# A change to a kernel

A Trainium2 kernel in Tile. Each change is traced through the code before it is run; then its result is given, and at the end why.

## The inputs

From the reference program:

~~~python
D_MODEL = 1024
BATCH = 1
SEQ = 512
DEPTH = 2
EXPAND = 2
D_INNER = EXPAND * D_MODEL
D_POOL = D_INNER // 2
D_SB = D_INNER - D_POOL
POOL_WINDOWS = (2, 4, 8, 16)
N_POOL_GROUPS = len(POOL_WINDOWS)
POOL_GROUP = D_POOL // N_POOL_GROUPS
SB_HEAD_DIM = 64
SB_HEADS = D_SB // SB_HEAD_DIM
SB_BLOCK = 128
CONV_WIDTH = 3
D_CONV = D_INNER
D_IN_EVEN = D_POOL + 3 * D_SB + D_INNER
D_IN_ODD = 3 * D_CONV + D_INNER
N_EVEN = (DEPTH + 1) // 2
N_ODD = DEPTH // 2
EPS = 1e-6
kernel_name = "hybrid_pool_stickbreak_shortconv_adaln"
_drawn_inputs = setup_inputs
def setup_inputs(seed: int = 0) -> dict:
    key = jax.random.key(seed)
    ks = jax.random.split(key, 16)
    f32 = jnp.float32
    D = D_MODEL
    nrm = lambda k, shp, sc: jax.random.normal(k, shp, f32) * sc
    return {
        "x": nrm(ks[0], (BATCH, SEQ, D), 1.0),
        "c": nrm(ks[1], (BATCH, D), 1.0),
        "norm_g": 1.0 + nrm(ks[2], (DEPTH, D), 0.02),
        "ada_w": nrm(ks[3], (DEPTH, D, 3 * D), 0.1 * D ** -0.5),
        "ada_b": nrm(ks[4], (DEPTH, 3 * D), 0.01),
        "even_w_in": nrm(ks[5], (N_EVEN, D, D_IN_EVEN), D ** -0.5),
        "pool_w": nrm(ks[6], (N_EVEN, N_POOL_GROUPS, POOL_GROUP, POOL_GROUP), POOL_GROUP ** -0.5),
        "pool_scale": 1.0 + nrm(ks[7], (N_EVEN, D_POOL), 0.02),
        "even_w_out": nrm(ks[8], (N_EVEN, D_INNER, D), D_INNER ** -0.5),
        "odd_w_in": nrm(ks[9], (N_ODD, D, D_IN_ODD), D ** -0.5),
        "conv_w": nrm(ks[10], (N_ODD, CONV_WIDTH, D_CONV), CONV_WIDTH ** -0.5),
        "conv_b": nrm(ks[11], (N_ODD, D_CONV), 0.01),
        "odd_w_out": nrm(ks[12], (N_ODD, D_INNER, D), D_INNER ** -0.5),
        "final_g": 1.0 + nrm(ks[13], (D,), 0.02),
    }
def setup_inputs(seed=0):
    import zlib
    import numpy as np
    out = dict(_drawn_inputs(seed))
    spreads = {}
    factors = {'ada_b': 2.971, 'pool_scale': 19.607, 'conv_b': 25.831, 'final_g': 7.533}
    for name, (base, spread) in spreads.items():
        noise = np.random.default_rng([zlib.crc32(name.encode()), seed]).standard_normal(out[name].shape)
        drawn = base * np.exp(spread * noise) if base else spread * noise
        out[name] = __import__('jax').numpy.asarray(drawn.astype(out[name].dtype))
    for name, factor in factors.items():
        out[name] = (out[name] * factor).astype(out[name].dtype)
    return out
~~~

## The kernel

This version passes the check below. Parts that the changes do not touch are left out, as marked.

~~~python
from contextlib import ExitStack
import concourse.bass as bass
import concourse.tile as tile
from concourse import mybir
from concourse.masks import make_identity
F32 = mybir.dt.float32
F32R = mybir.dt.float32r
AF = mybir.ActivationFunctionType
ALU = mybir.AluOpType
PSUM = bass.MemoryType.PSUM
PE = mybir.EngineType.PE
ACT = mybir.EngineType.Activation
DVE = mybir.EngineType.DVE
POOL = mybir.EngineType.Pool
SP = mybir.EngineType.SP
P = 128
S = 512
D = 1024
KT = D // P
EPS = 1e-6
WINDOWS = (2, 4, 8, 16)
PAD = 16
C_G = 0
C_B = 16
C_PS = 64
C_CW = 72
C_CB = 120
C_FG = 136
C_INV = 144
N_CST = 160
class Trunk:
    def __init__(self, ctx, tc, io):
        self.tc, self.nc, self.io = tc, tc.nc, io
        pool = lambda name, bufs, **kw: ctx.enter_context(tc.tile_pool(name=name, bufs=bufs, **kw))
        self.c1 = pool("c1", 1)
        self.wp = pool("wp", 2)
        self.yp = pool("yp", 9)
        self.ap = pool("ap", 1)
        self.tp = pool("tp", 2)
        self.pm = pool("pm", 3, space=PSUM)
        self.pz = pool("pz", 5, space=PSUM)
        self.units = []
        self.loaded = 0
        self.split_done = 0
        self.used = 0
    def t512(self, tag, n=S, bufs=2):
        return self.tp.tile([P, n], F32, tag=tag, name=tag, bufs=bufs)
    def hilo(self, hi, lo, src, eng=None, ordered=False):
        a = self.nc.scalar.copy(out=hi, in_=src)
        b = (eng or self.nc.vector).tensor_tensor(out=lo, in0=src, in1=hi.bitcast(F32), op=ALU.subtract)
        if ordered:
            self.tc.keep_in_program_order(a)
            self.tc.keep_in_program_order(b)
    def add_unit(self, src, cols=1024, lo_eng=None):
        self.units.append(dict(src=src, cols=cols, lo_eng=lo_eng, dst=None))
        return len(self.units) - 1
    def load_upto(self, n):
        while self.loaded < min(n, len(self.units)):
            u = self.units[self.loaded]
            u["raw"] = self.wp.tile([P, 1024], F32, tag="raw", name="raw", bufs=3)
            self.nc.sync.dma_start(u["raw"][:, : u["cols"]], u["src"])
            self.loaded += 1
    def split_upto(self, n, ordered=False):
        while self.split_done < min(n, len(self.units)):
            self.load_upto(self.split_done + 1)
            u = self.units[self.split_done]
            c = u["cols"]
            if u["dst"] is None:
                hi = self.wp.tile([P, 1024], F32R, tag="whi", name="whi", bufs=3)
                lo = self.wp.tile([P, 1024], F32R, tag="wlo", name="wlo", bufs=3)
            else:
                hi, lo = u["dst"]
            self.hilo(hi[:, :c], lo[:, :c], u["raw"][:, :c], u["lo_eng"], ordered)
            u["w"] = (hi, lo)
            self.split_done += 1
    def next_unit(self, ahead=2):
        i = self.used
        self.split_upto(i + 1)
        self.load_upto(i + 3)
        self.split_upto(i + 1 + ahead)
        self.load_upto(i + 4)
        self.used += 1
        return self.units[i]["w"]
    def ada_load(self, layer, part, kt, early=None):
        if early is not None:
            raw = early[:, (2 * kt + part) % 4]
        else:
            raw = self.wp.tile([P, 1024], F32, tag="araw", name="araw", bufs=3)
        self.nc.sync.dma_start(raw, self.io["ada"][layer, part * KT + kt])
        return raw
    def ada_dot(self, layer, part, kt, raw, ordered=False):
        nc = self.nc
        col = self.adacol(layer, part, kt)
        b = C_B + layer * 24 + part * KT + kt
        ins = nc.vector.tensor_tensor_reduce(
            raw, raw, self.cbc, 1.0, self.cst[:, b : b + 1], ALU.mult, ALU.add, col
        )
        if ordered:
            self.tc.keep_in_program_order(ins)
        if part == 1:
            nc.vector.scalar_tensor_tensor(
                col, col, 1.0, self.cst[:, C_G + layer * 8 + kt : C_G + layer * 8 + kt + 1], ALU.add, ALU.mult
            )
        elif part == 2:
            nc.vector.tensor_scalar_add(col, col, 1.0)
    def ada_next(self, n):
        for _ in range(min(n, len(self.ada_rest))):
            a = self.ada_rest.pop(0)
            self.ada_dot(*a, self.ada_load(*a), True)
    def adacol(self, layer, part, kt):
        i = layer * 24 + part * KT + kt
        return self.ada[:, i : i + 1]
    def square(self, kt, sl, out=None):
        sq = self.t512("t") if out is None else out
        n = sl.stop - sl.start
        self.nc.scalar.activation(sq[:, :n], self.x[kt][:, sl], AF.Square)
        return sq
    def colsum(self, ps, t, first, last):
        self.nc.tensor.matmul(ps, self.ones, t, start=first, stop=last)
    def rstd(self, ps, rs, sl):
        nc = self.nc
        n = sl.stop - sl.start
        y = rs[:, sl]
        nc.scalar.activation(y, ps, AF.Abs_reciprocal_sqrt, bias=self.eps, scale=1.0 / D)
        v = self.t512("sgp")[:, :n]
        r = self.t512("sgp")[:, :n]
        nc.scalar.activation(r, y, AF.Square)
        if n == S:
            nc.scalar.activation(v, ps, AF.Identity, bias=self.heps, scale=-0.5 / D)
        else:
            nc.vector.tensor_scalar(v, ps, -0.5 / D, -0.5 * EPS, ALU.mult, ALU.add)
        nc.vector.tensor_tensor(out=r, in0=r, in1=v, op=ALU.mult)
        nc.vector.scalar_tensor_tensor(y, r, 1.5, y, ALU.add, ALU.mult)
        return y
    def preload_rsqrt(self, after):
        n = after.shape[0]
        self.nc.scalar.activation(self.junk[:n], after, AF.Abs_reciprocal_sqrt, bias=self.eps[:n], scale=0.0)
    def h_scale(self, layer, kt, rstd, sl):
        t = self.t512("t")[:, : sl.stop - sl.start]
        self.nc.vector.scalar_tensor_tensor(
            t, self.x[kt][:, sl], self.adacol(layer, 1, kt), rstd, ALU.mult, ALU.mult
        )
        return t
    def h_hi(self, layer, kt, t, sl):
        self.nc.scalar.activation(self.hh[kt][:, sl], t, AF.Identity, bias=self.adacol(layer, 0, kt))
    def h_lo(self, layer, kt, t, sl):
        self.nc.vector.scalar_tensor_tensor(
            self.hl[kt][:, sl], t, self.adacol(layer, 0, kt), self.hh[kt][:, sl].bitcast(F32), ALU.add, ALU.subtract
        )
    def make_h(self, layer, kt, rstd, sl):
        t = self.h_scale(layer, kt, rstd, sl)
        self.h_hi(layer, kt, t, sl)
        self.h_lo(layer, kt, t, sl)
    def mm3(self, ps, wh, wl, xh, xl, first, last):
        mm = self.nc.tensor.matmul
        mm(ps, wh, xh, start=first, stop=False)
        mm(ps, wh, xl, start=False, stop=False)
        mm(ps, wl, xh, start=False, stop=last)
    def mtile(self):
        wh, wl = self.next_unit()
        ps = self.pm.tile([P, S], F32, tag="m", name="m")
        for k in range(KT):
            c = slice(k * P, (k + 1) * P)
            self.mm3(ps, wh[:, c], wl[:, c], self.hh[k], self.hl[k], k == 0, k == KT - 1)
        return ps
    def ytile(self):
        return (
            self.yp.tile([P, S], F32R, tag="yh", name="yh"),
            self.yp.tile([P, S], F32R, tag="yl", name="yl"),
        )
    def silu_ps(self, ps, tag):
        sg = self.t512(tag)
        self.nc.scalar.activation(sg, ps, AF.Sigmoid)
        self.nc.vector.tensor_tensor(out=sg, in0=sg, in1=ps, op=ALU.mult)
        return sg
    def out_mm(self, ps, w, ys, ks, sl=slice(0, S), n=8):
        wh, wl = w
        for k in ks:
            c = slice(k * P, (k + 1) * P)
            yh, yl = ys[k]
            self.mm3(ps[:, sl], wh[:, c], wl[:, c], yh[:, sl], yl[:, sl], k == 0, k == n - 1)
    def x_add(self, layer, mt, ps, sl=slice(0, S)):
        x = self.x[mt][:, sl]
        self.nc.vector.scalar_tensor_tensor(x, ps[:, sl], self.adacol(layer, 2, mt), x, ALU.mult, ALU.add)
    def mbank(self):
        return self.pm.tile([P, S], F32, tag="m", name="m")
    def zbank(self):
        return self.pz.tile([P, S], F32, tag="z", name="zb")
    def outproj(self, layer, ys, hook=None):
        for mt in range(8):
            w = self.next_unit()
            ps = self.mbank()
            self.out_mm(ps, w, ys, range(8))
            self.x_add(layer, mt, ps)
            if hook:
                hook(mt)
    def outproj_norm(self, layer, ys, late=None):
        acc = []
        full, ha, hb = slice(0, S), slice(0, 256), slice(256, S)
        def post(mt, ps):
            self.x_add(layer, mt, ps)
            if mt == 0:
                acc.append(self.square(mt, full, self.t512("yt", bufs=1)))
            else:
                sq = self.square(mt, full)
                self.nc.vector.tensor_tensor(out=acc[0], in0=acc[0], in1=sq, op=ALU.add)
        first = 0
        if late:
            w0, w1 = self.next_unit(), self.next_unit(1)
            p0, p1 = self.mbank(), self.mbank()
            early = (0, 1, 4, 5, 6)
            self.out_mm(p0, w0, ys, early)
            late()
            self.out_mm(p1, w1, ys, early)
            for ks in ((2, 3), (7,)):
                self.out_mm(p0, w0, ys, ks)
                self.out_mm(p1, w1, ys, ks)
            post(0, p0)
            post(1, p1)
            first = 2
        for mt in range(first, 6):
            w = self.next_unit()
            ps = self.mbank()
            self.out_mm(ps, w, ys, range(8))
            post(mt, ps)
        w6, w7 = self.next_unit(), self.next_unit(4)
        p6, p7 = self.mbank(), self.mbank()
        rs = self.t512("u", S + PAD, 1)
        acc = acc[0]
        def post6(sl):
            self.x_add(layer, 6, p6, sl)
            sq = self.square(6, sl, self.t512("u0", S + PAD, 1))[:, :256]
            self.nc.vector.tensor_tensor(out=acc[:, sl], in0=acc[:, sl], in1=sq, op=ALU.add)
        def post7(sl):
            self.x_add(layer, 7, p7, sl)
            return self.square(7, sl, self.t512("u1", S + PAD, 1))[:, :256]
        def stats(sl, sq):
            ps = self.zbank()[:, :256]
            self.colsum(ps, acc[:, sl], True, False)
            self.colsum(ps, sq, False, True)
            return self.rstd(ps, rs, sl)
        self.out_mm(p6, w6, ys, range(8), ha)
        post6(ha)
        self.out_mm(p7, w7, ys, range(8), ha)
        sq = post7(ha)
        self.out_mm(p6, w6, ys, range(5), hb)
        ra = stats(ha, sq)
        self.out_mm(p6, w6, ys, range(5, 8), hb)
        post6(hb)
        self.out_mm(p7, w7, ys, range(8), hb)
        sq = post7(hb)
        return ra, lambda: stats(hb, sq)
    def qk_post(self, ps, which):
# ... lines 254 to 256 left out
        if which == "q":
            qe = ap.tile([P, S], F32R, tag="qe", name="qe")
            qo = ap.tile([P, S], F32R, tag="qo", name="qo")
# ... lines 260 to 264 left out
        else:
            ks = []
            for own, oth, s in ((lo_half, hi_half, "e"), (hi_half, lo_half, "o")):
                kh = ap.tile([P, S], F32R, tag="kh" + s, name="kh" + s)
# ... lines 269 to 274 left out
    ZOFF = {3: 0, 2: 512, 0: 896, 1: 1024}
    TOFF = {0: 0, 1: 512, 3: 896, 2: 1024}
    def attn_z(self, par):
# ... lines 278 to 280 left out
        sw = self.ap.tile([P, 1280], F32, tag="s", name="s", bufs=2)
        fw = self.ap.tile([P, 1280], F32, tag="f", name="f", bufs=2)
        for blocks in ((3,), (2, 0), (1,)):
            ps = self.pz.tile([P, S], F32, tag="z", name="z")
# ... lines 285 to 306 left out
    def attn_t(self, sw):
        nc = self.nc
        ah = self.ap.tile([P, 1280], F32R, tag="ah", name="ah")
        al = self.ap.tile([P, 1280], F32R, tag="al", name="al")
        for cols in ((0,), (1, 3), (2,)):
            ps = self.pz.tile([P, S], F32, tag="z", name="z")
# ... lines 313 to 321 left out
    def attn_av(self, head, a):
        vs = self.vs
        ps = self.pm.tile([P, S], F32, tag="m", name="av")
# ... lines 325 to 334 left out
    def av_post(self, par, ps, yt):
        nc = self.nc
        own = slice(0, 64) if par == 0 else slice(64, 128)
        oth = slice(64, 128) if par == 0 else slice(0, 64)
        nc.scalar.copy(out=yt[own], in_=ps[oth])
        nc.vector.tensor_tensor(out=yt[own], in0=ps[own], in1=yt[own], op=ALU.add)
    def v_post(self, ps, tb):
        nc = self.nc
        d = self.vs[:, tb].rearrange("p (g c) -> p g c", c=256)
        sp = ps.rearrange("p (g c) -> p g c", c=128)
        nc.scalar.copy(out=d[:, :, 0:64], in_=sp[:, :, 0:64])
        nc.scalar.copy(out=d[:, :, 192:256], in_=sp[:, :, 64:128])
        nc.vector.tensor_tensor(
            out=d[:, :, 64:128], in0=sp[:, :, 0:64], in1=d[:, :, 0:64].bitcast(F32), op=ALU.subtract
        )
        nc.vector.tensor_tensor(
            out=d[:, :, 128:192], in0=sp[:, :, 64:128], in1=d[:, :, 192:256].bitcast(F32), op=ALU.subtract
        )
    def pool_u(self, ps, j):
        nc = self.nc
        w = WINDOWS[j // 2]
        N = S + PAD
        u = self.t512("u", N, 1)
        nc.gpsimd.memset(u[:, :PAD], 0.0)
        nc.scalar.copy(out=u[:, PAD:], in_=ps)
# ... lines 360 to 375 left out
        ys = []
# ... lines 377 to 391 left out
    def run(self):
        nc, io, tc = self.nc, self.io, self.tc
        c1 = self.c1
        self.crow = self.wp.tile([P, 1024], F32, tag="araw", name="crow", bufs=3)[0:1]
        nc.sync.dma_start(self.crow, io["c"])
        self.x = [c1.tile([P, S], F32, name="x%d" % k) for k in range(KT)]
        for k in range(KT):
            nc.sync.dma_start(self.x[k], io["x"][k])
        self.ident = c1.tile([P, P], F32, name="ident")
        make_identity(nc, self.ident)
        self.ones = c1.tile([P, P], F32, name="ones")
        nc.vector.memset(self.ones, 1.0)
        self.zero = self.ap.tile([P, S], mybir.dt.bfloat16, tag="ah", name="zero")
        nc.gpsimd.memset(self.zero, 0.0)
        self.mask = c1.tile([P, S], mybir.dt.bfloat16, name="mask")
# ... lines 407 to 411 left out
        small = c1.tile([P, 52], F32, name="small")
# ... lines 413 to 415 left out
        self.deps = c1.tile([P, 256], F32, name="deps")
        nc.vector.memset(self.deps, EPS * D / P)
        self.cst = c1.tile([P, N_CST], F32, name="cst")
        self.cbc = c1.tile([P, D], F32, name="cbc")
        self.hh = [c1.tile([P, S], F32R, name="hh%d" % k) for k in range(KT)]
        self.hl = [c1.tile([P, S], F32R, name="hl%d" % k) for k in range(KT)]
# ... lines 422 to 424 left out
    POOLS = (6, 7, 4, 5, 2, 3, 0, 1)
    def plan_l0(self):
        io = self.io
# ... lines 428 to 431 left out
        def m(kind, j):
            self.seq.append((kind, j))
            self.add_unit(io["w0m"][base[kind] + j])
        def pg(g):
            self.seq.append(("pg", g))
            self.add_unit(io["pw"][g], 512)
# ... lines 438 to 457 left out
        for mt in range(8):
            self.add_unit(io["w0o"][mt, 1])
    def start(self):
        nc, io = self.nc, self.io
        full = slice(0, S)
        crow = self.crow
        ha, hb = slice(0, 256), slice(256, S)
        halves = (ha, hb)
        mm = nc.tensor.matmul
        sg = self.ap.tile([P, 1024], F32, tag="s", name="csg", bufs=2)[0:1]
# ... lines 468 to 471 left out
        def warm_up(n):
            for _ in range(n):
                mm(warm, self.zero[:, :P], self.zero, start=True, stop=True)
        warm_up(4)
        ps = [self.zbank()[:, :256] for _ in range(2)]
        for p in ps:
            mm(p, self.ones, self.deps, start=True, stop=False)
        pc = [self.mbank() for _ in range(2)]
# ... lines 480 to 482 left out
        sqs = [self.ap.tile([P, 2, S], F32, tag="sf"[i % 2], name="sq", bufs=2) for i in range(4)]
# ... lines 484 to 497 left out
        ring = self.ap.tile([P, 4, 1024], F32, tag="vs", name="ring")
        raws = {}
        def load(part, k):
            if k < KT:
                raws[part, k] = self.ada_load(0, part, k, ring)
        def dot(part, k):
            if k < KT:
                self.ada_dot(0, part, k, raws[part, k])
# ... lines 506 to 513 left out
        def newton(p, sl):
            y = rstd[:, sl]
            nc.vector.scalar_tensor_tensor(r[:, sl], p, -0.5 / D, y2[:, sl], ALU.mult, ALU.mult)
            nc.vector.scalar_tensor_tensor(y, r[:, sl], 1.5, y, ALU.add, ALU.mult)
        def scale0(sl):
            nc.vector.scalar_tensor_tensor(
                t[:, sl], self.x[0][:, sl], self.adacol(0, 1, 0), rstd[:, sl], ALU.mult, ALU.mult
            )
        for p, sl in zip(ps, halves):
            nc.scalar.activation(rstd[:, sl], p, AF.Abs_reciprocal_sqrt, scale=1.0 / D)
            nc.scalar.activation(y2[:, sl], rstd[:, sl], AF.Square)
        dot(1, 0)
        newton(ps[0], ha)
        dot(0, 0)
        scale0(ha)
        newton(ps[1], hb)
        scale0(hb)
        pv = [self.zbank() for _ in range(4)]
        pq = [self.zbank()] + [self.mbank() for _ in range(3)]
        for k in range(KT):
            self.load_upto(k + 1)
            u = self.units[k]
            whi = self.wp.tile([P, 1024], F32R, tag="whi", name="whi", bufs=3)
            wlo = self.wp.tile([P, 1024], F32R, tag="wlo", name="wlo", bufs=3)
            if k:
                t = self.h_scale(0, k, rstd, full)
                dot(0, k)
                nc.scalar.copy(out=whi, in_=u["raw"])
                self.h_hi(0, k, t, full)
                dot(1, k + 1)
                self.h_lo(0, k, t, full)
            else:
                self.h_hi(0, 0, t[:, ha], ha)
                nc.scalar.copy(out=whi[:, :512], in_=u["raw"][:, :512])
                self.h_hi(0, 0, t[:, hb], hb)
                nc.scalar.copy(out=whi[:, 512:], in_=u["raw"][:, 512:])
                self.h_lo(0, 0, t[:, ha], ha)
                self.h_lo(0, 0, t[:, hb], hb)
            nc.vector.tensor_tensor(out=wlo, in0=u["raw"], in1=whi.bitcast(F32), op=ALU.subtract)
            if k == 0:
                dot(1, 1)
            self.split_done = self.used = k + 1
            load(1, k + 2), load(0, k + 2)
            self.load_upto(k + 3)
            f, l = k == 0, k == KT - 1
            tok = [slice(tb * P, (tb + 1) * P) for tb in range(4)]
            col = [slice(512 + i * P, 512 + (i + 1) * P) for i in range(4)]
            hh, hl = self.hh[k], self.hl[k]
            def product(bank, h, w, n):
                if bank < 4:
                    mm(pv[bank], h[:, tok[bank]], w[:, :512], start=f and n == 0, stop=l and n == 2)
                else:
                    mm(pq[bank - 4], w[:, col[bank - 4]], h, start=f and n == 0, stop=l and n == 2)
            passes = ((hh, whi), (hl, whi), (hh, wlo))
            if l:
                order = (5, 6, 4, 7, 0, 1, 2, 3)
                for bank in order:
                    product(bank, *passes[0], 0)
                for bank in order:
                    product(bank, *passes[1], 1)
                    product(bank, *passes[2], 2)
            else:
                for n, (h, w) in enumerate(passes):
                    for bank in range(8):
                        product(bank, h, w, n)
        nc.scalar.activation(self.junk, self.eps, AF.Sigmoid)
        self.split_upto(KT + 1)
        sgp = self.silu_ps(pq[1], "sgp")
        sga = self.silu_ps(pq[2], "sga")
        self.vs = self.ap.tile([P, 4, 1024], F32R, tag="vs", name="vs")
        self.qk_post(pq[0], "q")
        self.qk_post(pq[3], "k")
        for tb in range(4):
            self.v_post(pv[tb], tb)
        return sga, sgp
    def layer0(self):
        nc, io = self.nc, self.io
        self.plan_l0()
        self.plan_l1()
        self.kl = {}
        for e, z in (("e", slice(64, P)), ("o", slice(0, 64))):
            self.kl[e] = self.ap.tile([P, S], F32R, tag="kl" + e, name="kl" + e)
            nc.vector.memset(self.kl[e][z].bitcast(F32), 0.0)
        with self.tc.manual_schedule(engines={ACT, DVE, POOL}):
            sga0, sgp0 = self.start()
        sga = {0: sga0}
        self.ada_rest = [(0, 2, k) for k in range(KT)] + [(1, pt, k) for pt in range(3) for k in range(KT)]
        ya, yp, pin, sgp = {}, {}, {}, {self.POOLS[0]: sgp0}
        st = {}
        def tr(p, par):
            st["a"] = self.attn_t(st.pop(("s", p, par)))
        def av(p, par):
            if par == 0:
                st["yt"] = self.t512("yt", bufs=1)
            aps = self.attn_av(2 * p + par, st["a"])
            self.av_post(par, aps, st["yt"])
            if par == 1:
                t = self.t512("t")
                nc.vector.tensor_tensor(out=t, in0=st["yt"], in1=sga.pop(p), op=ALU.mult)
                ya[p] = self.ytile()
                self.hilo(ya[p][0], ya[p][1], t)
        def z(p, par):
            st[("s", p, par)] = self.attn_z(par)
        p = 0
        for kind, j in self.seq:
            if kind == "q":
                p = j
                ps = self.mtile()
                if j == 1:
                    z(0, 1)
                self.qk_post(ps, "q")
                if j > 1:
                    tr(j - 1, 0)
            elif kind == "k":
                self.qk_post(self.mtile(), "k")
                if j > 1:
                    av(j - 1, 0)
                    tr(j - 1, 1)
                else:
                    tr(0, 0)
            elif kind == "pg":
                yp[2 * j], yp[2 * j + 1] = self.pool_group(
                    j, (pin[2 * j], pin[2 * j + 1]), (sgp[2 * j], sgp[2 * j + 1])
                )
                if j == 1:
                    tr(7, 0)
            elif kind == "ga":
                sga[j] = self.silu_ps(self.mtile(), "sga")
                if j == 1:
                    av(0, 0)
                    tr(0, 1)
                z(j, 0)
            elif kind == "u":
                pin[j] = self.pool_u(self.mtile(), j)
                if p == 0:
                    z(0, 0)
                else:
                    z(p, 1)
                    av(p - 1, 1)
            elif kind == "gp":
                sgp[j] = self.silu_ps(self.mtile(), "sgp")
                if p == 7:
                    av(7, 0)
                    tr(7, 1)
            elif kind == "v":
                self.vs = self.ap.tile([P, 4, 1024], F32R, tag="vs", name="vs")
                pv = [self.zbank() for _ in range(4)]
                for i in range(4):
                    self.ada_next(2)
                    wh, wl = self.next_unit()
                    for kk in range(2):
                        k = 2 * i + kk
                        wc = slice(kk * 512, (kk + 1) * 512)
                        for tb in range(4):
                            c = slice(tb * P, (tb + 1) * P)
                            self.mm3v(
                                pv[tb], self.hh[k][:, c], self.hl[k][:, c], wh[:, wc], wl[:, wc], k == 0, k == KT - 1
                            )
                for tb in range(4):
                    self.v_post(pv[tb], tb)
            else:
                if j == 0:
                    ys = [yp[i] for i in self.POOLS[:4]] + [ya[i] for i in range(4)]
                    self.outproj(0, ys, lambda mt: self.ada_next(2))
                else:
                    def late():
                        av(7, 1)
                        ys[7] = ya[7]
                        self.preload_rsqrt(st["yt"][:, 0:1])
                        vs = self.ap.tile([P, 4, 1024], F32R, tag="vs", name="vw")
                        for i in range(2):
                            self.units[self.l1_first + i]["dst"] = (vs[:, 2 * i], vs[:, 2 * i + 1])
                        self.units[self.l1_first + 3]["dst"] = tuple(
                            self.ap.tile([P, 1024], F32R, tag=t, name="vw") for t in ("ah", "al")
                        )
                    ys = [yp[i] for i in self.POOLS[4:]] + [ya[4 + i] for i in range(3)] + [None]
                    self.ra, self.second = self.outproj_norm(0, ys, late)
    def mm3v(self, ps, hh, hl, wh, wl, first, last):
        mm = self.nc.tensor.matmul
        mm(ps, hh, wh, start=first, stop=False)
        mm(ps, hh, wl, start=False, stop=False)
        mm(ps, hl, wh, start=False, stop=last)
    def plan_l1(self):
        io = self.io
        self.l1_first = len(self.units)
        for g in range(2):
            for j in range(8 * g, 8 * g + 8):
                for part in (1, 2, 3, 0):
                    self.add_unit(io["w1m"][part * 16 + j])
            for mt in range(8):
                self.add_unit(io["w1o"][mt, g])
    def layer1(self):
        nc = self.nc
        ha, hb = slice(0, 256), slice(256, S)
        ra = self.ra
        ws = [self.next_unit(0) for _ in range(4)]
        pj = [self.mbank() for _ in range(2)] + [self.zbank() for _ in range(2)]
        for half, sl in enumerate((ha, hb)):
            for k in range(KT):
                self.make_h(1, k, ra, sl)
                c = slice(k * P, (k + 1) * P)
                for (wh, wl), ps in zip(ws, pj):
                    self.mm3(ps[:, sl], wh[:, c], wl[:, c], self.hh[k][:, sl], self.hl[k][:, sl], k == 0, k == KT - 1)
                if half == 0 and k == 2:
                    rb = self.second()
                if half == 1 and k < 4 and k % 2:
                    self.split_upto(self.used + k // 2 + 1, True)
            ra = rb
        ys = []
        for j in range(16):
            get = (lambda: pj.pop(0)) if j == 0 else self.mtile
            pc = get()
            gc = self.t512("t")
            nc.scalar.copy(out=gc, in_=pc)
            pu = get()
            cu = self.t512("u", S + PAD, 1)
            nc.gpsimd.memset(cu[:, :PAD], 0.0)
            nc.vector.tensor_tensor(out=cu[:, PAD:], in0=pu, in1=gc, op=ALU.mult)
            acc = self.t512("t2")
            wc = lambda i: self.cst[:, C_CW + i * 16 + j : C_CW + i * 16 + j + 1]
            nc.vector.tensor_scalar(
                acc, cu[:, PAD:], wc(2), self.cst[:, C_CB + j : C_CB + j + 1], ALU.mult, ALU.add
            )
            for i in (1, 0):
                o = PAD - 2 + i
                nc.vector.scalar_tensor_tensor(acc, cu[:, o : o + S], wc(i), acc, ALU.mult, ALU.add)
            pg = get()
            sg = self.t512("sga")
            nc.scalar.activation(sg, pg, AF.Silu)
            pb = get()
            nc.vector.tensor_tensor(out=acc, in0=acc, in1=pb, op=ALU.mult)
            nc.vector.tensor_tensor(out=acc, in0=acc, in1=sg, op=ALU.mult)
            y = self.ytile()
            self.hilo(y[0], y[1], acc)
            ys.append(y)
            self.ada_next(1)
            if j == 7:
                self.outproj(1, ys)
                ys = []
        self.preload_rsqrt(sg[:, 0:1])
        ra, second = self.outproj_norm(1, ys)
        fg = lambda k: self.cst[:, C_FG + k : C_FG + k + 1]
        def scale(k, sl):
            x = self.x[k][:, sl]
            nc.scalar.activation(x, x, AF.Copy, scale=fg(k))
        for half, sl in enumerate((ha, hb)):
            gps = (2, 3, 4, 5, 6) if half == 0 else (3, 4, 5)
            tags = (("khe", "kho", "kle", "klo"), ("qe", "qo", "s", "f"))[half]
            o = [self.ap.tile([P, 2, 256], F32, tag=t, name="o", bufs=2 if t in "sf" else 1) for t in tags]
            for k in gps:
                scale(k, sl)
            if half:
                ra = second()
            for k in (0, 3, 1, 4, 2, 5, 6, 7):
                d, x = o[k // 2][:, k % 2], self.x[k][:, sl]
                if k in gps:
                    nc.gpsimd.tensor_tensor(out=d, in0=x, in1=ra, op=ALU.mult)
                else:
                    nc.vector.scalar_tensor_tensor(d, x, fg(k), ra, ALU.mult, ALU.mult)
            for q in range(4):
                (nc.scalar if half and q > 1 else nc.sync).dma_start(self.io["out"][half, q], o[q])
def _layout(inp):
    import numpy as np
    f = lambda n: np.asarray(inp[n])
    col = lambda a, n: a.reshape(n, P).T
    mt = lambda w, n: w.reshape(KT, P, n, P).transpose(2, 1, 0, 3).reshape(n, P, KT * P)
    a = {}
    a["x"] = f("x")[0].T.reshape(KT, P, S)
    a["c"] = f("c")
    a["ada"] = f("ada_w").transpose(0, 2, 1).reshape(2, 24, P, D)
    w0 = f("even_w_in")[0]
    v = w0[:, 3072:4096]
    sel = np.concatenate([w0[:, :3072], w0[:, 4096:]], axis=1)
    a["w0m"] = mt(sel, 40)
    a["w0s"] = np.concatenate(
        [v[:, :512], w0[:, 1024:1152], w0[:, 4864:4992], w0[:, 5120:5248], w0[:, 2048:2176]], axis=1
    ).reshape(KT, P, 1024)
    a["w0v"] = v[:, 512:].reshape(4, 2, P, 512).transpose(0, 2, 1, 3).reshape(4, P, 1024)
    wo = lambda w: w.reshape(16, P, 8, P).transpose(2, 1, 0, 3)
    w0o = wo(f("even_w_out")[0])
    pools = list(Trunk.POOLS)
    order = pools[:4] + [8, 9, 10, 11] + pools[4:] + [12, 13, 14, 15]
    a["w0o"] = w0o[:, :, order].reshape(8, P, 2, 1024).transpose(0, 2, 1, 3)
    a["pw"] = f("pool_w")[0].reshape(4, 2, P, 256).transpose(0, 2, 1, 3).reshape(4, P, 512)
    a["w1m"] = mt(f("odd_w_in")[0], 64)
    a["w1o"] = wo(f("odd_w_out")[0]).reshape(8, P, 2, 1024).transpose(0, 2, 1, 3)
    inv = np.broadcast_to((1.0 / np.arange(1, 17)).astype(np.float32), (P, 16))
    a["cst"] = np.concatenate(
        [
            col(f("norm_g"), 16), col(f("ada_b"), 48), col(f("pool_scale"), 8), col(f("conv_w"), 48),
# ... lines 804 to 806 left out
    )
    return {k: np.ascontiguousarray(t) for k, t in a.items()}
def kernel(**inputs):
    import numpy as np
    import concourse.bacc as bacc
    from concourse.bass_utils import run_bass_kernel_spmd
    nc = bacc.Bacc("TRN2", target_bir_lowering=False, num_devices=1, dynamic_dma_scratch_size=1024)
    a = _layout(inputs)
    arrays = {"in_" + k: v for k, v in a.items()}
    io = {
        k: nc.dram_tensor("in_" + k, v.shape, mybir.dt.from_np(v.dtype), kind="ExternalInput").ap()
        for k, v in a.items()
    }
    io["out"] = nc.dram_tensor("out", (2, 4, P, 2, 256), F32, kind="ExternalOutput").ap()
    with tile.TileContext(nc) as tc:
        with ExitStack() as ctx:
            Trunk(ctx, tc, io).run()
    r = run_bass_kernel_spmd(nc, [arrays], core_ids=[0])
    o = np.asarray(r.results[0]["out"]).transpose(0, 4, 1, 3, 2)
    return np.ascontiguousarray(o).reshape(1, S, D)
~~~

## The check

Each version is built for the chip and then run in the instruction-level simulator with its race detector on. The run must end, and the outputs must be finite and agree with the reference within bounds. A version can fail by a data race, a semaphore race, a deadlock, NaN or inf, wrong values, a read of memory that it has not written, or a refusal by the build. The simulator fills memory that was never written with NaN and refuses most reads of bytes that still belong to an earlier tile. Tile gives a tile its slot at its first write; tiles of one tag take their slots in the order in which the code first writes them, while other ready work may be reordered; a deadlock over slots is found when the kernel is built. The race detector takes semaphore waits and drains, with what follows from them, as order. Queue order serves between TensorE's matmuls and transposes, except in the row-tile case below; on another engine it does not order a compute instruction's write after an earlier compute instruction's read, whatever the distance. It also counts as data races, when nothing orders them, two engines on one PSUM bank and 32-partition quadrant, reads included; two matmuls from different row tiles of one tiling mode into one bank and quadrant; and two Pool instructions in which different Q7 cores both read or both write the same 16 partitions, the cores being counted from each operand's start partition. A wait on an engine's compute instruction covers its earlier compute instructions. Most reads of SBUF or PSUM bytes last written under another tensor's name are refused, padding included.

## Change 1, to the kernel above

~~~diff
--- before.py
+++ after.py
@@ -693,24 +693,158 @@
         mm(ps, hh, wh, start=first, stop=False)
         mm(ps, hh, wl, start=False, stop=False)
         mm(ps, hl, wh, start=False, stop=last)
+    PAIRED = range(2, 16)
     def plan_l1(self):
         io = self.io
         self.l1_first = len(self.units)
-        for g in range(2):
-            for j in range(8 * g, 8 * g + 8):
-                for part in (1, 2, 3, 0):
-                    self.add_unit(io["w1m"][part * 16 + j])
-            for mt in range(8):
-                self.add_unit(io["w1o"][mt, g])
+        for j in range(2):
+            for part in (1, 2, 3, 0):
+                self.add_unit(io["w1m"][part * 16 + j])
+        for mt in range(8):
+            self.add_unit(io["w1o"][mt, 0])
+        for part in (3, 0):
+            self.add_unit(io["w1m"][part * 16 + 15])
+        for mt in range(8):
+            self.add_unit(io["w1o"][mt, 1])
+    def make_t(self):
+        nc = self.nc
+        ha, hb = slice(0, 256), slice(256, S)
+        sub = dict(op=ALU.subtract)
+        self.T = {}
+        t12 = self.ap.tile([P, 4, 1024], F32R, tag="vs", name="t12")
+        sums = []
+        for k in range(4):
+            f1, f2 = self.hf[k], self.hf[k + 4]
+            a = self.yp.tile([P, S], F32, tag="yl", name="ta")
+            b = self.yp.tile([P, S], F32, tag="yl", name="tb")
+            nc.vector.tensor_tensor(out=a[:, ha], in0=f1[:, ha], in1=f1[:, hb], **sub)
+            nc.vector.scalar_tensor_tensor(a[:, hb], f2[:, hb], -1.0, a[:, ha], ALU.mult, ALU.subtract)
+            nc.vector.tensor_tensor(out=b[:, ha], in0=f2[:, hb], in1=f1[:, hb], **sub)
+            nc.vector.scalar_tensor_tensor(b[:, hb], a[:, hb], -1.0, f2[:, ha], ALU.mult, ALU.subtract)
+            sums.append((a, b))
+        for k in range(4):
+            a, b = sums[k]
+            d = t12[:, k]
+            self.hilo(d[:, :S], d[:, S:], a)
+            e = self.ap.tile([P, 1024], F32R, tag="sf"[k % 2], name="t34", bufs=2)
+            self.hilo(e[:, :S], e[:, S:], b)
+            for n, (t, o) in enumerate(((d, 0), (d, 256), (e, 0), (e, 256))):
+                self.T[n + 1, k] = (t[:, o : o + 256], t[:, S + o : S + o + 256])
+    def moving(self, what, k):
+        if what[0] == "T":
+            return self.T[int(what[1]), k]
+        kk = k + 4 * (what[1] == "2")
+        sl = slice(0, 256) if what[2] == "1" else slice(256, S)
+        return self.hh[kk][:, sl], self.hl[kk][:, sl]
+    def load_pair(self, m1, m2):
+        nc, w = self.nc, self.io["w1m"]
+        i = self.pair_no = getattr(self, "pair_no", -1) + 1
+        r1 = self.wp.tile([P, 1024], F32, tag="raw", name="r1", bufs=3)
+        r2 = self.ap.tile([P, 1280], F32, tag=("ah", "al")[i % 2], name="r2")[:, :1024]
+        r3 = self.ap.tile([P, S], F32, tag=("kle", "klo")[i % 2], name="r3")
+        nc.sync.dma_start(r2, w[m2])
+        nc.sync.dma_start(r1, w[m1])
+        nc.sync.dma_start(r3, w[m2, :, 512:])
+        nc.gpsimd.dma_start(
+            r2.rearrange("p (a c) -> p a c", a=2),
+            w[m1 : m2 + 1 : m2 - m1, :, :512].rearrange("a p c -> p a c"), accum_op=ALU.add,
+        )
+        return dict(r1=r1, r2=r2, r3=r3)
+    def prep(self, pr, what):
+        nc = self.nc
+        r1, r2 = pr["r1"], pr["r2"]
+        k1, k2 = slice(0, 512), slice(512, 1024)
+        src = {
+            "W11": r1[:, k1], "W12": r1[:, k2], "W22": pr["r3"], "S1": r2[:, k2], "S2": r2[:, k2],
+            "S3": r2[:, k1], "S4": r1[:, k2],
+        }[what]
+        if what == "S2":
+            nc.vector.tensor_tensor(out=src, in0=src, in1=r1[:, k1], op=ALU.add)
+        self.prod_no += 1
+        d = self.wp.tile([P, 1024], F32R, tag=("whi", "wlo")[self.prod_no % 2], name="wp", bufs=3)
+        self.hilo(d[:, k1], d[:, k2], src)
+        if what == "W12":
+            nc.vector.tensor_tensor(out=src, in0=src, in1=r2[:, k2], op=ALU.add)
+        pr[what + "d"] = d
+    def product(self, pr, what, mov, bank, first):
+        d = pr.pop(what + "d")
+        mm = self.nc.tensor.matmul
+        ps = pr[bank]
+        for k in range(4):
+            hi, lo = d[:, k * P : (k + 1) * P], d[:, 512 + k * P : 512 + (k + 1) * P]
+            bh, bl = self.moving(mov, k)
+            mm(ps, hi, bh, start=first and k == 0, stop=False, skip_group_check=True)
+            mm(ps, hi, bl, start=False, stop=False, skip_group_check=True)
+            mm(ps, lo, bh, start=False, stop=k == 3, skip_group_check=True)
+    def step(self, pr, n):
+        nc = self.nc
+        ha, hb = slice(0, 256), slice(256, S)
+        copy = nc.scalar.copy
+        if n == 1:
+            pr["X"] = self.zbank()[:, ha]
+            self.product(pr, "W11", "B11", "X", True)
+            pr["t12"] = self.t512("sgp")
+            copy(out=pr["t12"][:, ha], in_=pr["X"])
+        elif n == 5:
+            pr["Z"] = self.zbank()[:, ha]
+            self.product(pr, "S1", "T1", "Z", True)
+        elif n == 6:
+            self.product(pr, "S2", "T2", "X", False)
+            copy(out=pr["t12"][:, hb], in_=pr["X"])
+        elif n == 2:
+            pr["Y"] = self.mbank()[:, ha]
+            self.product(pr, "W12", "B21", "Y", True)
+            pr["o1"] = self.t512(pr["tag"])
+            nc.vector.tensor_tensor(out=pr["o1"][:, ha], in0=pr["Y"], in1=pr["t12"][:, ha], op=ALU.add)
+        elif n == 7:
+            self.product(pr, "S3", "T3", "X", False)
+            t3 = self.t512("u%d" % pr["odd"], S + PAD, 1)[:, ha]
+            copy(out=t3, in_=pr["X"])
+            pr["o2"] = self.t512(pr["tag"])
+            nc.vector.scalar_tensor_tensor(pr["o2"][:, hb], pr["Z"], -1.0, t3, ALU.mult, ALU.subtract)
+        elif n == 4:
+            self.product(pr, "W22", "T4", "X", False)
+            nc.scalar.activation(pr["o2"][:, ha], pr["X"], AF.Copy, scale=-1.0)
+        else:
+            self.product(pr, "S4", "B22", "Z", False)
+            nc.vector.tensor_tensor(out=pr["o1"][:, hb], in0=pr["Z"], in1=pr["t12"][:, hb], op=ALU.add)
+            pr["done"](pr["o1"], pr["o2"])
+    WEIGHT = {1: "W11", 2: "W12", 3: "S4", 4: "W22", 5: "S1", 6: "S2", 7: "S3"}
+    def conv(self, j, gc, u):
+        nc = self.nc
+        cu = self.t512("u", S + PAD, 1)
+        nc.gpsimd.memset(cu[:, :PAD], 0.0)
+        nc.vector.tensor_tensor(out=cu[:, PAD:], in0=u, in1=gc, op=ALU.mult)
+        acc = self.t512("t2")
+        wc = lambda i: self.cst[:, C_CW + i * 16 + j : C_CW + i * 16 + j + 1]
+        nc.scalar.activation(
+            acc, cu[:, PAD:], AF.Identity, scale=wc(2), bias=self.cst[:, C_CB + j : C_CB + j + 1]
+        )
+        for i in (1, 0):
+            o = PAD - 2 + i
+            nc.vector.scalar_tensor_tensor(acc, cu[:, o : o + S], wc(i), acc, ALU.mult, ALU.add)
+        return acc
+    def gated(self, acc, gb, sg):
+        nc = self.nc
+        nc.vector.tensor_tensor(out=acc, in0=acc, in1=gb, op=ALU.mult)
+        nc.vector.tensor_tensor(out=acc, in0=acc, in1=sg, op=ALU.mult)
+        y = self.ytile()
+        self.hilo(y[0], y[1], acc)
+        return y
     def layer1(self):
         nc = self.nc
         ha, hb = slice(0, 256), slice(256, S)
         ra = self.ra
+        hf = [self.ap.tile([P, 2, S], F32, tag="sf"[i % 2], name="hf", bufs=2) for i in range(4)]
+        self.hf = [hf[k // 2][:, k % 2] for k in range(KT)]
         ws = [self.next_unit(0) for _ in range(4)]
         pj = [self.mbank() for _ in range(2)] + [self.zbank() for _ in range(2)]
         for half, sl in enumerate((ha, hb)):
             for k in range(KT):
-                self.make_h(1, k, ra, sl)
+                t = self.h_scale(1, k, ra, sl)
+                self.h_hi(1, k, t, sl)
+                self.h_lo(1, k, t, sl)
+                nc.scalar.activation(self.hf[k][:, sl], t, AF.Identity, bias=self.adacol(1, 0, k))
                 c = slice(k * P, (k + 1) * P)
                 for (wh, wl), ps in zip(ws, pj):
                     self.mm3(ps[:, sl], wh[:, c], wl[:, c], self.hh[k][:, sl], self.hl[k][:, sl], k == 0, k == KT - 1)
@@ -719,37 +853,83 @@
                 if half == 1 and k < 4 and k % 2:
                     self.split_upto(self.used + k // 2 + 1, True)
             ra = rb
-        ys = []
-        for j in range(16):
-            get = (lambda: pj.pop(0)) if j == 0 else self.mtile
-            pc = get()
-            gc = self.t512("t")
-            nc.scalar.copy(out=gc, in_=pc)
-            pu = get()
-            cu = self.t512("u", S + PAD, 1)
-            nc.gpsimd.memset(cu[:, :PAD], 0.0)
-            nc.vector.tensor_tensor(out=cu[:, PAD:], in0=pu, in1=gc, op=ALU.mult)
-            acc = self.t512("t2")
-            wc = lambda i: self.cst[:, C_CW + i * 16 + j : C_CW + i * 16 + j + 1]
-            nc.vector.tensor_scalar(
-                acc, cu[:, PAD:], wc(2), self.cst[:, C_CB + j : C_CB + j + 1], ALU.mult, ALU.add
-            )
-            for i in (1, 0):
-                o = PAD - 2 + i
-                nc.vector.scalar_tensor_tensor(acc, cu[:, o : o + S], wc(i), acc, ALU.mult, ALU.add)
+        ys = {}
+        def classic(j, get, acc=None, sums=None):
+            if acc is None:
+                pc = get()
+                gc = self.t512("t")
+                nc.scalar.copy(out=gc, in_=pc)
+                acc = self.conv(j, gc, get())
+            if sums:
+                sums()
             pg = get()
             sg = self.t512("sga")
             nc.scalar.activation(sg, pg, AF.Silu)
-            pb = get()
-            nc.vector.tensor_tensor(out=acc, in0=acc, in1=pb, op=ALU.mult)
-            nc.vector.tensor_tensor(out=acc, in0=acc, in1=sg, op=ALU.mult)
-            y = self.ytile()
-            self.hilo(y[0], y[1], acc)
-            ys.append(y)
+            ys[j] = self.gated(acc, get(), sg)
             self.ada_next(1)
-            if j == 7:
-                self.outproj(1, ys)
-                ys = []
+            return sg
+        classic(0, lambda: pj.pop(0))
+        accs = {}
+        self.prod_no = 0
+        def done_a(j):
+            def f(gc, u):
+                accs[j] = self.conv(j, gc, u)
+            return f
+        def done_b(j):
+            def f(gb, gate):
+                nc.scalar.activation(gate, gate, AF.Silu)
+                ys[j] = self.gated(accs.pop(j), gb, gate)
+                self.ada_next(1)
+            return f
+        pairs = []
+        for j in self.PAIRED:
+            pairs.append(dict(m=(16 + j, 32 + j), tag="t", done=done_a(j), odd=0, j=j))
+            if j < 15:
+                pairs.append(dict(m=(j, 48 + j), tag="sga", done=done_b(j), odd=1, j=j))
+        order = []
+        for i, pr in enumerate(pairs):
+            last = pairs[i - 1] if i else None
+            order += [(pr, 1), (pr, 5)]
+            if last and not last.get("early"):
+                order += [(last, 4)]
+            order += [(pr, 6), (pr, 2)]
+            if last and not last.get("early"):
+                order += [(last, 3)]
+            order += [(pr, 7)]
+            if pr["j"] == 8 and pr["odd"]:
+                pr["early"] = True
+                order += [("out", 0), (pr, 4), (pr, 3)] + [("out", mt) for mt in range(1, 8)]
+        order += [("tail", 0), (pairs[-1], 4), (pairs[-1], 3)]
+        loaded = [0]
+        def load_to(n):
+            while loaded[0] < min(n, len(pairs)):
+                pr = pairs[loaded[0]]
+                pr.update(self.load_pair(*pr["m"]))
+                loaded[0] += 1
+        classic(1, self.mtile, sums=lambda: (self.make_t(), load_to(1)))
+        load_to(2)
+        prepped, held = 0, 0
+        for i, (pr, n) in enumerate(order):
+            while prepped < len(order) and not isinstance(order[prepped][0], str) and prepped < i + 6:
+                q, m = order[prepped]
+                if m == 1:
+                    load_to(pairs.index(q) + 2)
+                self.prep(q, self.WEIGHT[m])
+                prepped += 1
+            if pr == "out":
+                if n == 0:
+                    prepped = i
+                w = self.next_unit(1 if n < 7 else 0)
+                ps = self.mbank()
+                self.out_mm(ps, w, [ys[q] for q in range(8)], range(8))
+                self.x_add(1, n, ps)
+                prepped = max(prepped, i + 1)
+            elif pr == "tail":
+                prepped = i + 1
+            else:
+                self.step(pr, n)
+        sg = classic(15, self.mtile, accs.pop(15))
+        ys = [ys[q] for q in range(8, 16)]
         self.preload_rsqrt(sg[:, 0:1])
         ra, second = self.outproj_norm(1, ys)
         fg = lambda k: self.cst[:, C_FG + k : C_FG + k + 1]
~~~

### Trace

1. The diff, hunk by hunk.
 - `plan_l1`: layer 1's unit list becomes, from L = `l1_first`, L..L+7 (j = 0, 1), L+8..L+15 (`w1o` half 0), L+16 and L+17 (parts 3 and 0 of j = 15), L+18..L+25 (`w1o` half 1).
 - `make_t`: T operands in tags `yl`, `vs`, `s`, `f`.
 - `load_pair`: `r1` in tag `raw` (3 buffers, shared with the units), `r2` in `ah`/`al`, `r3` in `kle`/`klo`, plus an accumulating Pool DMA.
 - `prep`: split weights in `whi`/`wlo`, alternately. `product`/`step`: banks X, Z (`z`), Y (`m`), temporaries `sgp`, `t`, `sga`, `u0`, `u1`.
 - `conv`, `gated`: the old body, the first tap now on ScalarE.
 - `layer1`: `hf` in `s`/`f`; blocks 0, 1 and half of 15 classic, the rest through `order`.

2. Is the seven-product algebra right? Write A for the weights (rows m1, m2; columns by K half) and B for h. `r2` starts as `w[m2]`; the accumulate adds A11 to its first half and A21 to its second. So S3 = A11+A21, S1 = A21+A22. S2 adds `r1[:, k1]`: A11+A21+A22. After W12 is split, `r1[:, k2]` gains `r2[:, k2]`. The prep order 1, 5, 6, 2 means that is S2 by then, so S4 = A12+S2.
 The T values are T1 = B11−B12, T2 = B12−B11−B22, T3 = B22−B12, T4 = B22−B12+B11−B21. `o1[:, ha]` is A12·B21+A11·B11, which is C11. The other three quarters are Winograd's recurrences with the second row of A and the signs of S1, S2, T1 and T2 flipped, and the −1 factors in steps 7 and 4 undo the flip of the row. Values close.

3. Is `r2` raced by the accumulating DMA? The Trainium skill's DMA page warns that an accumulate beside another access of the same bytes needs the earlier DMA's semaphore. Both name the same tile `r2`, so Tile's dependency on it makes the Pool DMA wait for the sync load; its two destination halves are disjoint. It is issued from Pool, the engine that page requires. `w[m1 : m2 + 1 : m2 - m1]` gives two rows: for j = 2, rows 18 and 34, or 2 and 50. Closed as to order; the small DMA scratch of 1024 is unresolved here.

4. Do the T operands find slots and written bytes? `hf` is filled for k = 0..7 in both halves before `classic(1)`. `yl` has 9 buffers: ys[0] plus 8 sums, and the sums die at their `hilo`. Each `t34` replaces an `hf` tile whose last readers are in the first loop of `make_t`. `t12` takes `vs` after the two `vw` units of block 0. Every read slice, `[:, :1024]` included, is written. Closed.

5. Is X read safely in mid-accumulation? Step 1 starts the bank, `copy(out=pr["t12"][:, ha], in_=pr["X"])` reads, and steps 6, 7 and 4 add with `first` False. No other group opens in that bank: Z and Y are separate tiles. The PSUM page allows a synchronised read in the middle of a group, and Tile orders the read. Two pairs alive hold four `z` banks of five. Closed.

6. Which units are held while the pairs run? In `next_unit`, `load_upto(i + 4)` loads through index i+3, and `ahead=2` splits through i+2. The last `mtile` of `classic(1)` has i = L+7: L+8 and L+9 are split, each keeping one `whi` and one `wlo`, and L+10 keeps one `raw`. They stay so until "out". That leaves one `whi`, one `wlo` and two `raw` slots.
 Can the pairs run on that? Products consume preps in the order they are made, so one slot of each tag suffices. For `raw`, pairs 0 and 1 take the two slots. Pair 2's `r1` waits for pair 0's S4 prep, which needs pair 1's `r1` at most. This turns over: slow, but no cycle.

7. The "out" stretch follows pair 13 (j = 8, odd). By then `load_to(15)` has loaded pair 14's `r1`. Raw holders: L+10, pair 13, pair 14.
 - n = 0, i = L+8: `load_upto(L+12)` wants L+11's raw. Pair 13's S4 prep comes later in the code, but needs only a `whi`/`wlo` slot, and L+8 frees one after its matmuls. It can run while the load waits; pair 13's slot goes to L+11. No cycle.
 - n = 1, i = L+9: L+10 is split, L+12 loaded. Holders: pair 14, L+11, L+12.
 - n = 5, i = L+13: split through L+14, loaded through L+16. Holders: pair 14, L+15, L+16.
 - n = 6, i = L+14: L+15 split, L+17 loaded. Holders: pair 14, L+16, L+17.
 - n = 7, i = L+15, `ahead` 0: no new split, yet `load_upto(i + 4)` still asks for L+18. All three slots are taken.

8. What frees a `raw` slot after that? Could pair 14 finish? The order after "out" is (14,1) (14,5) (14,6) (14,2) (14,7) (15,1) (15,5) (14,4) (15,6) (15,2) (14,3). Pair 14's `r1` is last read by the prep of S4, at (14,3).
 Pair 15's `r1` is written in the code after L+18's raw, so it must take its slot later. Counting preps from (14,1) as 1, (15,6) is prep 9 and (14,3) is prep 11, of one tag by parity. Prep 9 reads pair 15's `r1`, and prep 11's tile in that tag is first written only after it. So prep 11 waits for pair 15's `r1`, that for L+18's raw, and that for a slot which prep 11, or a split of L+16 or L+17, must release.

9. Could the splits of L+16 and L+17 come sooner? Only `split_upto` makes them, and after "out" its next call is in `classic(15, self.mtile, accs.pop(15))`, behind all pairs. Their `whi` and `wlo` tiles come after every remaining prep's in tag order, those of pair 15 included. Reordering other ready work does not lift a slot order. Even if pair 14's `r1` were freed, L+16, L+17 and L+18 would own all three `raw` buffers until that late split, while pairs 15 to 26 still need `r1`. The cycle does not depend on timing.

10. Remaining places. `t` and `sga` hold `o1` and `o2` of one pair, and the next pair of that kind comes two pairs later, after `done`. `accs[j]` in `t2` dies in `done_b(j)` before the second next conv. The new engine operands (DVE on SBUF with at most one PSUM input, ACT reading PSUM) are legal. No second fault appears.

11. Weighing: algebra, PSUM use and tile contents hold. The certain fault is the unit prefetch at n = 7, which leaves the `raw` tag to L+16..L+18 while the later pairs draw `r1` from the same three buffers. The forecast is a slot deadlock, found when the kernel is built. A refusal of the Pool DMA by the build is a lesser possibility.

Verdict before the run: it deadlocks (chance of passing: 4 in 100).

### Result

The version deadlocked.

~~~text
DeadlockException: Deadlock detected!
Tile u_7132 (needed by I-7133, InstMemset from kernel.py::816) is waiting for a slot of tag 'u' (without tag= or offset=, a tile's tag is its name) of pool 'tp' (bufs=1); all of that tag's slots are held by u_6862.
Tile raw_6606 (needed by I-6607, InstDMACopy from kernel.py::61) is waiting for a slot of tag 'raw' (without tag= or offset=, a tile's tag is its name) of pool 'wp' (bufs=3); all of that tag's slots are held by r1_6131, raw_6546, raw_6578.
If the tiles on a line above must be live at the same time, raise bufs= for their tag or give some of them another tag.
  line 1001, in kernel: with tile.TileContext(nc) as tc:
~~~

## Trying a fix

Steps 7 to 9 found this: raw_6606 is unit L+18's load, r1_6131 pair 14's, raw_6546 and raw_6578 units L+16 and L+17. u_7132 behind u_6862 is downstream. Capping only L+18 leaves pair 15's `r1` stuck; so units L+16 to L+25 must enter the list after the pairs.

~~~diff
--- before.py
+++ after.py
@@ -703,8 +703,4 @@
         for mt in range(8):
             self.add_unit(io["w1o"][mt, 0])
-        for part in (3, 0):
-            self.add_unit(io["w1m"][part * 16 + 15])
-        for mt in range(8):
-            self.add_unit(io["w1o"][mt, 1])
     def make_t(self):
         nc = self.nc
@@ -929,4 +925,8 @@
             else:
                 self.step(pr, n)
+        for part in (3, 0):
+            self.add_unit(self.io["w1m"][part * 16 + 15])
+        for mt in range(8):
+            self.add_unit(self.io["w1o"][mt, 1])
         sg = classic(15, self.mtile, accs.pop(15))
         ys = [ys[q] for q in range(8, 16)]
~~~

`load_upto` stops at `len(self.units)`, so the "out" stretch ends with L+15 and leaves only pair 14's `r1` in `raw`. Pair 15 takes a free slot, and later pairs alternate as pairs 0 to 13 did, with more room. The last ten units keep their order and load after the pairs. Remaining risks are faults hidden behind the deadlock: the accumulating Pool DMA with its small scratch, a race, or the accuracy of the seven products. Chance of passing: 77 in 100.

The patched version passed the check.

The build now gets past the slot allocation, and the patched version passes the simulator check; it was not run on a chip. The patch cures the fault for the check and keeps the seven products and the accumulating DMA. It gives up the prefetch of L+16 to L+18 across the pairs; L+19 to L+25 were never to be loaded before them. A cap inside `load_upto`, lifted after the pairs, would be another place. The "must" above is too strong for L+16: with only that unit loaded, two `raw` slots would remain for the later pairs, as L+10 left two for pairs 0 to 13.

## Why change 1 failed

The rule comes from the check: tiles of one tag take slots in the order of their first writes in the code, and Tile's slot order is judged when the kernel is built. Before the change, layer 1 drew `raw` tiles only through `load_upto`, and `split_upto` read them in that same order, so the oldest holder was always the next to be released.

On a chip. The build stops while the instructions are being ordered, so no program exists and nothing reaches a chip.

The trace in hindsight. Steps 7 and 8 decided it and hold, with step 9 adding that L+16 and L+17 have no early split. The patched version's pass bears out step 6: pairs 0 to 13 run with `raw` short of one slot. Since the patch touches neither `load_pair`, with its accumulating Pool DMA, nor the products, the pass also speaks for steps 2 and 3 and against the refusal by the build that step 11 kept as a lesser possibility. The trace did not foresee the other wait in the message, on `u`, which follows from the same stalled pair.

To carry over. When a change lets a second stream draw tiles from a tag that a run-ahead prefetch also fills, list the holders of that tag at the last prefetch before the streams switch, and find what releases each; prefetched units read only after the other stream can lock it out.
